# Completion tracking of the four x row-tile loads at the kernel's start, and the waits of TensorE and ScalarE on them

A Trainium2 kernel in raw Bass, reviewed for correctness before it was run.

## The reference

~~~python
import jax, jax.numpy as jnp
from jax import lax
import numpy as np
import math
D_MODEL = 1024
BATCH = 1
SEQ = 512
DEPTH = 1
HEAD_DIM = 64
N_HEADS = D_MODEL // HEAD_DIM
N_HEADS_A = N_HEADS // 2
N_HEADS_B = N_HEADS - N_HEADS_A
DILATED_CONFIGS = ((128, 1), (512, 4), (2048, 16))
BLOCK = 128
KV_RANK = D_MODEL // 8
IDX_HEADS = 8
IDX_DIM = 64
IDX_SCALE = (IDX_HEADS * IDX_DIM) ** -0.5
TOPK_MAX = 256
D_FF = -(-8 * D_MODEL // (3 * 256)) * 256
EPS = 1e-6
SPLITS = (N_HEADS_A * HEAD_DIM, N_HEADS_A * HEAD_DIM, N_HEADS_A * HEAD_DIM,
          N_HEADS_B * HEAD_DIM, KV_RANK,
          IDX_HEADS * IDX_DIM, IDX_DIM, IDX_HEADS)
D_IN = sum(SPLITS)
def rmsnorm(x, g):
    xf = x.astype(jnp.float32)
    y = xf * lax.rsqrt(jnp.mean(xf * xf, axis=-1, keepdims=True) + EPS)
    return (y * g.astype(jnp.float32)).astype(x.dtype)
def alibi_slopes():
    s = 2.0 ** (-8.0 * (np.arange(N_HEADS, dtype=np.float32) + 1.0) / N_HEADS)
    return jnp.asarray(s[0::2], jnp.float32), jnp.asarray(s[1::2], jnp.float32)
def dilated_branch(q, k, v, window, dilation, slopes):
    bsz, seq, nh, hd = q.shape
    n = seq // dilation
    nb = -(-n // BLOCK)
    n_pad = nb * BLOCK
    w_res = window // dilation
    assert w_res <= BLOCK
    g = bsz * dilation
    def to_res(a):
        a = a.reshape(bsz, n, dilation, nh, hd).transpose(0, 2, 3, 1, 4).reshape(g, nh, n, hd)
        return jnp.pad(a, ((0, 0), (0, 0), (0, n_pad - n), (0, 0)))
    qr, kr, vr = to_res(q), to_res(k), to_res(v)
    def band(a):
        cur = a.reshape(g, nh, nb, BLOCK, hd)
        prev = jnp.pad(a, ((0, 0), (0, 0), (BLOCK, 0), (0, 0)))[:, :, :n_pad].reshape(g, nh, nb, BLOCK, hd)
        return jnp.concatenate([prev, cur], axis=3)
    kb, vb = band(kr), band(vr)
    qb = qr.reshape(g, nh, nb, BLOCK, hd)
    s = jnp.einsum('ghnqd,ghnkd->ghnqk', qb, kb).astype(jnp.float32) * (hd ** -0.5)
    dist = np.arange(BLOCK)[:, None] - np.arange(2 * BLOCK)[None, :] + BLOCK
    key_pos = np.arange(nb)[:, None] * BLOCK - BLOCK + np.arange(2 * BLOCK)[None, :]
    mask = ((dist >= 0) & (dist <= w_res))[None] & (key_pos >= 0)[:, None, :]
    bias = -slopes[:, None, None] * jnp.asarray(dist * dilation, jnp.float32)[None]
    s = jnp.where(mask[None, None], s + bias[None, :, None], -jnp.inf)
    m = jnp.max(s, axis=-1, keepdims=True)
    p = jnp.exp(s - m)
    l = jnp.sum(p, axis=-1, keepdims=True)
    o = jnp.einsum('ghnqk,ghnkd->ghnqd', (p / l).astype(v.dtype), vb)
    lse = (m + jnp.log(l))[..., 0]
    o = o.reshape(g, nh, n_pad, hd)[:, :, :n].reshape(bsz, dilation, nh, n, hd)
    o = o.transpose(0, 3, 1, 2, 4).reshape(bsz, seq, nh, hd)
    lse = lse.reshape(g, nh, n_pad)[:, :, :n].reshape(bsz, dilation, nh, n)
    lse = lse.transpose(0, 3, 1, 2).reshape(bsz, seq, nh)
    return o, lse
def dilated_mixture(q, k, v, slopes):
    outs, lses = [], []
    for window, dilation in DILATED_CONFIGS:
        o, lse = dilated_branch(q, k, v, window, dilation, slopes)
        outs.append(o.astype(jnp.float32))
        lses.append(lse)
    alpha = jax.nn.softmax(jnp.stack(lses, 0), axis=0)
    out = jnp.sum(alpha[..., None] * jnp.stack(outs, 0), axis=0)
    return out.astype(q.dtype)
def sparse_attention(q_idx, k_idx, w_idx, q_lat, c_kv, slopes):
    bsz, seq = c_kv.shape[0], c_kv.shape[1]
    nb = seq // BLOCK
    topk = min(TOPK_MAX, seq // 4)
    s_pos = jnp.arange(seq)
    k_idx_f = k_idx.astype(jnp.float32)
    def block_fn(i):
        start = i * BLOCK
        qi = lax.dynamic_slice_in_dim(q_idx, start, BLOCK, axis=1).astype(jnp.float32)
        wi = lax.dynamic_slice_in_dim(w_idx, start, BLOCK, axis=1).astype(jnp.float32)
        ql = lax.dynamic_slice_in_dim(q_lat, start, BLOCK, axis=1)
        t_pos = start + jnp.arange(BLOCK)
        logits = jnp.einsum('bqhd,bkd->bqhk', qi, k_idx_f)
        score = jnp.einsum('bqh,bqhk->bqk', wi, jax.nn.relu(logits))
        score = jnp.where(s_pos[None, None, :] <= t_pos[None, :, None], score, -jnp.inf)
        _, idx = lax.top_k(score, topk)
        c_sel = jax.vmap(lambda cb, ib: cb[ib])(c_kv, idx)
        s = jnp.einsum('bqhr,bqkr->bhqk', ql, c_sel).astype(jnp.float32) * (HEAD_DIM ** -0.5)
        dist = (t_pos[None, :, None] - idx).astype(jnp.float32)
        s = s - slopes[None, :, None, None] * dist[:, None]
        s = jnp.where((idx <= t_pos[None, :, None])[:, None], s, -jnp.inf)
        p = jax.nn.softmax(s, axis=-1)
        return jnp.einsum('bhqk,bqkr->bqhr', p.astype(c_sel.dtype), c_sel)
    o = lax.map(block_fn, jnp.arange(nb))
    return o.transpose(1, 0, 2, 3, 4).reshape(bsz, seq, o.shape[3], o.shape[4])
def first_inputs(seed: int = 0) -> dict:
    key = jax.random.key(seed)
    ks = jax.random.split(key, 16)
    f32 = jnp.float32
    nrm = lambda k, shape, scale: jax.random.normal(k, shape, f32) * scale
    return {
        "x": nrm(ks[0], (BATCH, SEQ, D_MODEL), 1.0),
        "c": nrm(ks[1], (BATCH, D_MODEL), 1.0),
        "w_ada": nrm(ks[2], (DEPTH, D_MODEL, 6 * D_MODEL), 0.5 * D_MODEL ** -0.5),
        "b_ada": nrm(ks[3], (DEPTH, 6 * D_MODEL), 0.01),
        "g_attn": 1.0 + nrm(ks[4], (DEPTH, D_MODEL), 0.02),
        "w_in": nrm(ks[5], (DEPTH, D_MODEL, D_IN), D_MODEL ** -0.5),
        "kv_norm_g": 1.0 + nrm(ks[6], (DEPTH, KV_RANK), 0.02),
        "w_uk": nrm(ks[7], (DEPTH, N_HEADS_B, HEAD_DIM, KV_RANK), HEAD_DIM ** -0.5),
        "w_uv": nrm(ks[8], (DEPTH, N_HEADS_B, KV_RANK, HEAD_DIM), KV_RANK ** -0.5),
        "w_out": nrm(ks[9], (DEPTH, D_MODEL, D_MODEL), D_MODEL ** -0.5),
        "g_ffn": 1.0 + nrm(ks[10], (DEPTH, D_MODEL), 0.02),
        "w_gu": nrm(ks[11], (DEPTH, D_MODEL, 2 * D_FF), D_MODEL ** -0.5),
        "w_down": nrm(ks[12], (DEPTH, D_FF, D_MODEL), D_FF ** -0.5),
        "g_final": 1.0 + nrm(ks[13], (D_MODEL,), 0.02),
    }
def first_block(x, c, w_ada, b_ada, g_attn, w_in, kv_norm_g, w_uk, w_uv, w_out, g_ffn, w_gu, w_down, g_final):
    bsz, seq, _ = x.shape
    slopes_a, slopes_b = alibi_slopes()
    offsets = [int(o) for o in np.cumsum(SPLITS)[:-1]]
    c_act = jax.nn.silu(c)
    for l in range(DEPTH):
        mod = c_act @ w_ada[l] + b_ada[l]
        sh1, sc1, ga1, sh2, sc2, ga2 = [m[:, None, :] for m in jnp.split(mod, 6, axis=-1)]
        h = rmsnorm(x, g_attn[l]) * (1.0 + sc1) + sh1
        proj = h @ w_in[l]
        qa, ka, va, qb, ckv, qi, ki, wi = jnp.split(proj, offsets, axis=-1)
        shp_a = (bsz, seq, N_HEADS_A, HEAD_DIM)
        out_a = dilated_mixture(qa.reshape(shp_a), ka.reshape(shp_a), va.reshape(shp_a), slopes_a)
        ckv = rmsnorm(ckv, kv_norm_g[l])
        q_lat = jnp.einsum('bthd,hdr->bthr', qb.reshape(bsz, seq, N_HEADS_B, HEAD_DIM), w_uk[l])
        o_lat = sparse_attention(qi.reshape(bsz, seq, IDX_HEADS, IDX_DIM), ki, wi * IDX_SCALE,
                                 q_lat, ckv, slopes_b)
        out_b = jnp.einsum('bthr,hrd->bthd', o_lat, w_uv[l])
        mixed = jnp.concatenate([out_a.reshape(bsz, seq, -1), out_b.reshape(bsz, seq, -1)], axis=-1)
        x = x + ga1 * (mixed @ w_out[l])
        h2 = rmsnorm(x, g_ffn[l]) * (1.0 + sc2) + sh2
        gate, up = jnp.split(h2 @ w_gu[l], 2, axis=-1)
        x = x + ga2 * ((jax.nn.silu(gate) * up) @ w_down[l])
    return rmsnorm(x, g_final)
D_MIX = 2 * D_MODEL
D_CONV = D_MIX // 2
D_LRU = D_MIX - D_CONV
CONV_GROUPS = 8
LRU_HEADS = 8
LRU_HEAD_DIM = D_LRU // LRU_HEADS
CONV_KERNEL = 31
SHORT_CONV = 4
LRU_C = 8.0
D_IN_2 = 3 * D_CONV + 2 * D_LRU
def rmsnorm_2(x, g):
    xf = x.astype(jnp.float32)
    y = xf * lax.rsqrt(jnp.mean(xf * xf, axis=-1, keepdims=True) + EPS)
    return (y * g.astype(jnp.float32)).astype(x.dtype)
def layernorm(x, g, b):
    xf = x.astype(jnp.float32)
    mu = jnp.mean(xf, axis=-1, keepdims=True)
    var = jnp.mean(jnp.square(xf - mu), axis=-1, keepdims=True)
    y = (xf - mu) * lax.rsqrt(var + EPS)
    return (y * g.astype(jnp.float32) + b.astype(jnp.float32)).astype(x.dtype)
def causal_depthwise_conv(v, w, b):
    k, ch = w.shape
    y = lax.conv_general_dilated(
        v, w.astype(v.dtype)[:, None, :], window_strides=(1,),
        padding=[(k - 1, 0)], dimension_numbers=("NWC", "WIO", "NWC"),
        feature_group_count=ch)
    return y + b.astype(v.dtype)
def linear_scan(a, bx):
    def step(h, inp):
        a_t, b_t = inp
        h = a_t * h + b_t
        return h, h
    h0 = jnp.zeros((a.shape[0], a.shape[2]), jnp.float32)
    _, hs = lax.scan(step, h0, (jnp.swapaxes(a, 0, 1), jnp.swapaxes(bx, 0, 1)))
    return jnp.swapaxes(hs, 0, 1)
def second_inputs(seed: int = 0) -> dict:
    key = jax.random.key(seed)
    ks = jax.random.split(key, 24)
    f32 = jnp.float32
    nrm = lambda k, s, sc: (jax.random.normal(k, s, f32) * sc)
    x = jax.random.normal(ks[0], (BATCH, SEQ, D_MODEL), f32)
    c = jax.random.normal(ks[1], (BATCH, D_MODEL), f32)
    norm_g = 1.0 + nrm(ks[2], (DEPTH, D_MODEL), 0.05)
    mod_w = nrm(ks[3], (DEPTH, D_MODEL, 3 * D_MODEL), 0.5 * D_MODEL ** -0.5)
    mod_b = nrm(ks[4], (DEPTH, 3 * D_MODEL), 0.02)
    w_in = nrm(ks[5], (DEPTH, D_MODEL, D_IN_2), D_MODEL ** -0.5)
    dw_w = nrm(ks[6], (DEPTH, CONV_KERNEL, D_CONV), CONV_KERNEL ** -0.5)
    dw_b = nrm(ks[7], (DEPTH, D_CONV), 0.02)
    cln_g = 1.0 + nrm(ks[8], (DEPTH, D_CONV), 0.05)
    cln_b = nrm(ks[9], (DEPTH, D_CONV), 0.02)
    pw2_w = nrm(ks[10], (DEPTH, D_CONV, D_CONV), D_CONV ** -0.5)
    pw2_b = nrm(ks[11], (DEPTH, D_CONV), 0.02)
    sc_w = nrm(ks[12], (DEPTH, SHORT_CONV, D_LRU), SHORT_CONV ** -0.5)
    sc_b = nrm(ks[13], (DEPTH, D_LRU), 0.02)
    wr = nrm(ks[14], (DEPTH, LRU_HEADS, LRU_HEAD_DIM, LRU_HEAD_DIM), LRU_HEAD_DIM ** -0.5)
    br = nrm(ks[15], (DEPTH, D_LRU), 0.02)
    wi = nrm(ks[16], (DEPTH, LRU_HEADS, LRU_HEAD_DIM, LRU_HEAD_DIM), LRU_HEAD_DIM ** -0.5)
    bi = nrm(ks[17], (DEPTH, D_LRU), 0.02)
    a0 = jax.random.uniform(ks[18], (DEPTH, D_LRU), f32, 0.9, 0.999)
    s = a0 ** (1.0 / LRU_C)
    lam = jnp.log(s) - jnp.log1p(-s)
    w_out = nrm(ks[19], (DEPTH, D_MIX, D_MODEL), D_MIX ** -0.5)
    final_g = 1.0 + nrm(ks[20], (D_MODEL,), 0.05)
    return {"x": x, "c": c, "norm_g": norm_g, "mod_w": mod_w, "mod_b": mod_b,
            "w_in": w_in, "dw_w": dw_w, "dw_b": dw_b, "cln_g": cln_g, "cln_b": cln_b,
            "pw2_w": pw2_w, "pw2_b": pw2_b, "sc_w": sc_w, "sc_b": sc_b,
            "wr": wr, "br": br, "wi": wi, "bi": bi, "lam": lam,
            "w_out": w_out, "final_g": final_g}
def second_block(x, c, norm_g, mod_w, mod_b, w_in, dw_w, dw_b, cln_g, cln_b,
              pw2_w, pw2_b, sc_w, sc_b, wr, br, wi, bi, lam, w_out, final_g):
    bsz, seq, _ = x.shape
    c_act = jax.nn.silu(c)
    for l in range(DEPTH):
        mod = c_act @ mod_w[l] + mod_b[l]
        shift, scale, gate = jnp.split(mod, 3, axis=-1)
        h = rmsnorm_2(x, norm_g[l]) * (1.0 + scale[:, None, :]) + shift[:, None, :]
        u = h @ w_in[l]
        cv, cg, cs, lx, ls = jnp.split(
            u, [D_CONV, 2 * D_CONV, 3 * D_CONV, 3 * D_CONV + D_LRU], axis=-1)
        v = cv * jax.nn.sigmoid(cg)
        v = causal_depthwise_conv(v, dw_w[l], dw_b[l])
        v = jax.nn.silu(layernorm(v, cln_g[l], cln_b[l]))
        v = v @ pw2_w[l] + pw2_b[l]
        y_conv = v * jax.nn.silu(cs)
        xs = causal_depthwise_conv(lx, sc_w[l], sc_b[l])
        xh = xs.reshape(bsz, seq, LRU_HEADS, LRU_HEAD_DIM)
        r = jax.nn.sigmoid(jnp.einsum("bshd,hde->bshe", xh, wr[l]).reshape(bsz, seq, D_LRU) + br[l])
        i = jax.nn.sigmoid(jnp.einsum("bshd,hde->bshe", xh, wi[l]).reshape(bsz, seq, D_LRU) + bi[l])
        log_a = (-LRU_C * r.astype(jnp.float32)
                 * jax.nn.softplus(-lam[l].astype(jnp.float32)))
        a = jnp.exp(log_a)
        mult = jnp.sqrt(-jnp.expm1(2.0 * log_a))
        bx = mult * (i * xs).astype(jnp.float32)
        hs = linear_scan(a, bx).astype(x.dtype)
        y_lru = hs * jax.nn.silu(ls)
        y = jnp.concatenate([y_conv, y_lru], axis=-1) @ w_out[l]
        x = x + (1.0 + gate[:, None, :]) * y
    return rmsnorm_2(x, final_g)
def setup_inputs(seed=0):
    out = dict(first_inputs(seed))
    for name, value in second_inputs(seed + 1).items():
        if name != "x":
            out[name + "_2"] = value
    return out
def reference(
    x, c, w_ada, b_ada, g_attn, w_in, kv_norm_g, w_uk, w_uv, w_out, g_ffn, w_gu, w_down,
    g_final, c_2, norm_g_2, mod_w_2, mod_b_2, w_in_2, dw_w_2, dw_b_2, cln_g_2, cln_b_2, pw2_w_2,
    pw2_b_2, sc_w_2, sc_b_2, wr_2, br_2, wi_2, bi_2, lam_2, w_out_2, final_g_2,
):
    x = first_block(
        x, c, w_ada, b_ada, g_attn, w_in, kv_norm_g, w_uk, w_uv, w_out, g_ffn, w_gu, w_down,
        g_final,
    )
    return second_block(
        x, c_2, norm_g_2, mod_w_2, mod_b_2, w_in_2, dw_w_2, dw_b_2, cln_g_2, cln_b_2, pw2_w_2,
        pw2_b_2, sc_w_2, sc_b_2, wr_2, br_2, wi_2, bi_2, lam_2, w_out_2, final_g_2,
    )
_drawn_inputs = setup_inputs
def setup_inputs(seed=0):
    import zlib
    import numpy as np
    out = dict(_drawn_inputs(seed))
    spreads = {}
    factors = {'b_ada': 3.321,
     'g_attn': 3.475,
     'kv_norm_g': 8.0,
     'g_ffn': 8.0,
     'dw_b_2': 6.475,
     'cln_g_2': 3.789,
     'cln_b_2': 8.0,
     'pw2_b_2': 7.011,
     'br_2': 46.048,
     'bi_2': 8.0}
    for name, (base, spread) in spreads.items():
        noise = np.random.default_rng([zlib.crc32(name.encode()), seed]).standard_normal(out[name].shape)
        drawn = base * np.exp(spread * noise) if base else spread * noise
        out[name] = __import__('jax').numpy.asarray(drawn.astype(out[name].dtype))
    for name, factor in factors.items():
        out[name] = (out[name] * factor).astype(out[name].dtype)
    return out
~~~

## The kernel before

This version failed with a semaphore race:

~~~text
SemaphoreRace: Activation (I-4756) waits for semaphore $104 x_loaded >= 16, which can be met by SP (I-160) (incremented it to 16) and also by SP (I-163) (incremented it to 64): on hardware the wait may pass after either.
~~~

Parts that the change does not touch are left out, as marked.

~~~python
from contextlib import ExitStack
import concourse.bass as bass
from concourse import mybir
F32 = mybir.dt.float32
F32R = mybir.dt.float32r
ALU = mybir.AluOpType
ACT = mybir.ActivationFunctionType
P = 128
T = 512
TT = T // P
D = 1024
KD = D // P
D_FF = 2816
KF = D_FF // P
HD = 64
NH = 8
TOPK = 128
EPS = 1e-6
BIG = 1.0e30
NCOL = 256
CONV = 31
SHORT = 4
PADV, PADL = CONV - 1, SHORT - 1
QSCALE = -(HD ** -0.5)
IDX_SCALE = (8 * 64) ** -0.5
W_IN_COLS = [2304, 2048, 2560, 1536, 1792, 0, 256, 512, 768, 1024, 1280]
N_IN = len(W_IN_COLS)
C_OUT = N_IN
C_GU = C_OUT + 4
C_DOWN = C_GU + 2 * (D_FF // NCOL)
C_IN2 = C_DOWN + 12
C_LRU = C_IN2 + 20
C_PW2 = C_LRU + 4
C_OUT2 = C_PW2 + 4
C_END = C_OUT2 + 4
ADA1, ADA2 = 24, 12
ADA_FIRST = 8
ADA_WINDOW = {0: 3, 1: 3, 2: 3, 3: 0, 4: 2, 5: 2}
ADA_AFTER = {2: 0, 3: 1, 4: 2, 5: 1, 6: 2, 7: 1, 8: 2, 9: 1, 10: 1, 11: 1, 12: 1}
ADA_ATT = ADA_FIRST + sum(ADA_WINDOW.values())
ADA_LOOP = ADA_ATT + 4
ADA_PAIRS = ((0, 4), (1, 5), (2, 6), (3, 7))
ADA_PE = [c for pair in ADA_PAIRS for c in pair]
ADA_BUF = [0, 2, 5, 7, 1, 4, 6, 8] + [n % 4 for n in range(ADA_ATT - ADA_FIRST)] + [0, 1, 0, 1]
ITEMS = [(kind, h, i) for kind in "AB" for h in range(NH) for i in range(TT)]
PAIRS = [(i, h) for i in range(1, TT) for h in range(NH)]
PAIRS_PER_TILE = 4
ADA_ORD = {c: n for n, c in enumerate(c for c in range(ADA1 + ADA2) if c not in ADA_PE)}
ADA_DVE = ADA_ORD[ADA_LOOP]
ADA_ACC = [o % 4 if o < ADA_ORD[ADA_ATT] else o % 2 for o in range(ADA_DVE)]
ADA_ITEMS = KD + 1
LRU_SLOT = 10
MEAN_AFTER, VAR_AFTER, SPREAD_AFTER = 1, 3, 4
LN_CHUNKS = (3,)
RES_AT = (3, 5, 7)
WARM = 4
TAPS_V, TAPS_LX, TAPS_BEFORE = 31, 16, 26
TAPS_A, TAPS_B = (10, 10, 10, 10), (10, 10, 10, 18)
VECS = [("b_ada", 48), ("mod_b_2", 24), ("g_attn", 8), ("g_ffn", 8), ("g_final", 8), ("norm_g_2", 8),
        ("final_g_2", 8), ("cln_g_2", 8), ("cln_b_2", 8), ("pw2_b_2", 8), ("sc_b_2", 8), ("dw_b_2", 8),
        ("br_2", 8), ("bi_2", 8), ("lam_2", 8), ("sc_w_2", 32), ("pad", 48), ("dw_w_2", 248)]
VROW = {}
# ... lines 63 to 66 left out
NVEC_DMAS = len(VECS) - 1 + 1
SETS = 8
def build(nc, a, out):
    with ExitStack() as ctx:
# ... lines 71 to 80 left out
        def sem(name):
            return ctx.enter_context(nc.semaphore(name))
# ... lines 83 to 110 left out
        causal, _ = fixed("causal_sb", [P, 2, P])
        ada_bufs = [fixed(f"ada_stage{b}", [P, KD, NCOL])[0] for b in range(2)]
        ada_acc = [fixed(f"ada_acc{b}", [P, 2, NCOL])[0] for b in range(2)]
        qaT, at_qa = fixed("qaT", [P, 4, T])
        kaT, at_ka = fixed("kaT", [P, 4, T])
        va, at_va = fixed("va", [P, TT, T])
        qbT, at_qb = fixed("qbT", [P, 4, T])
        x_nat, _ = fixed("x_nat", [P, TT, D], at=at_qa)
        at_score = offset[0]
        score = [None] + [fixed(f"score{i}", [P, P * (i + 1)])[0] for i in range(1, TT)]
        work = [None] + [fixed(f"work{i}", [P, P * (i + 1)])[0] for i in range(1, TT)]
        probs = tmp[2:4] + [fixed(f"probs{b}", [P, T], at=at_score + 2048 * b)[0] for b in range(2)]
        top8 = [None] + [fixed(f"top8_{i}", [P, 8])[0] for i in range(1, TT)]
        qiT, at_qi = fixed("qiT", [P, 4, T])
        qlatT = [fixed(f"qlatT{b}", [P, T], at=at_qi + 2048 * b)[0] for b in range(2)]
        olat = [fixed(f"olat{b}", [P, T], at=at_qi + 2048 * (2 + b))[0] for b in range(2)]
        kiT, at_ki = fixed("kiT", [P, T])
        ckv, at_ckv = fixed("ckv", [P, TT, P])
        ckvT, _ = fixed("ckvT", [P, T])
        wuk, _ = fixed("wuk", [P, 4, P])
        wuv, at_wuv = fixed("wuv", [P, NH, HD])
        probsT, at_probsT = map(list, zip(*[fixed(f"probsT{b}", [P, TT, P]) for b in range(2)]))
        ada_acc += [fixed(f"ada_acc{b + 2}", [P, 2, NCOL], at=at_probsT[b])[0] for b in range(2)]
        probsT.append(fixed("probsT2", [P, TT, P], at=at_ki)[0])
        comb, at_comb = zip(*[fixed(f"comb{b}", [P, T]) for b in range(2)])
        relu = [fixed(f"relu{b}", [P, T], at=at_comb[b])[0] for b in range(2)]
        table = [fixed(f"table{b}", [P, T])[0] for b in range(2)]
        kvg, _ = fixed("kvg", [P, P])
        for b, at in enumerate((at_va, at_ka, at_qb, at_qi, at_score, at_ki, at_probsT[0]), start=2):
            ada_bufs.append(fixed(f"ada_stage{b}", [P, KD, NCOL], at=at)[0])
        ada_stage = [ada_bufs[b] for b in ADA_BUF]
        x_sq, _ = fixed("x_squared", [P, D], at=at_lo)
        ada_row = [ada_acc[o % 2][:, o // 2 % 2, :] for o in range(4)]
        wiT, _ = fixed("wiT", [P, T], at=at_comb[0])
        vrow, _ = fixed("vrow", [P, 4, P], at=at_wuv)
        offset[0] = region
        ff_hi, _ = fixed("ff_hi", [P, KF, T], F32R)
        ff_lo, _ = fixed("ff_lo", [P, KF, T], F32R)
        ada2_stage, _ = fixed("ada2_stage", [P, KD, NCOL])
        ada2_acc, _ = fixed("ada2_acc", [P, NCOL])
        offset[0] = region
        v_pad, at_v = fixed("v_pad", [P, KD, PADV + T])
        l_pad, at_l = fixed("l_pad", [P, KD, PADL + 1 + T])
        conv, at_conv = fixed("conv", [P, KD, T])
        lgate, at_lgate = fixed("lgate", [P, KD, T])
        cgate, _ = fixed("cgate", [P, KD, T])
        wr, _ = fixed("wr_sb", [P, 8, P])
        wi, _ = fixed("wi2_sb", [P, 8, P])
        decay = [fixed(f"decay{m}", [P, T])[0] for m in range(2)]
        hidden = [fixed("hidden0", [P, T])[0], rstd]
        lru_hi, _ = fixed("lru_hi", [P, KD, T], F32R, at=at_lgate)
        lru_lo, _ = fixed("lru_lo", [P, KD, PADL + 1 + T], F32R, at=at_l)
        ln_hi, _ = fixed("ln_hi", [P, KD, T], F32R, at=at_v)
        ln_lo, _ = fixed("ln_lo", [P, KD, T], F32R, at=at_conv)
        o_nat, _ = fixed("o_nat", [P, TT, D], at=at_v)
        bank = [ctx.enter_context(nc.psum_tensor(f"bank{b}", [P, 512], F32)) for b in range(8)]
        def col(name, j):
            c = VROW[name] + j
            return vcol[:, c:c + 1]
        def modc(j):
            return mod[:, j:j + 1]
        SH1, SC1, GA1, SH2, SC2, GA2, SH3, SC3, GA3 = (KD * j for j in range(9))
        s_c = sem("c_loaded")
        s_ident = sem("ident_loaded")
        s_const = sem("constants_loaded")
        s_vec = sem("vector_rows_loaded")
        s_x = sem("x_loaded")
        s_late = sem("head_weights_loaded")
        s_lruw = sem("lru_weights_loaded")
        s_stage = [sem(f"w_stage_loaded{b}") for b in range(2)]
        s_hi = sem("w_hi_ready")
        s_lo = sem("w_lo_ready")
        s_wused = sem("w_used")
        s_ada = [sem(f"ada_loaded{b}") for b in range(9)]
        s_adadir = sem("ada_rows_summed")
        s_rowsb = sem("ada_rows_copied")
        s_rowmm = sem("ada_rows_turned")
        s_mod1 = sem("first_mod_ready")
        s_adaloop = sem("ada_loop_loaded")
        s_adastep = sem("ada_step")
        s_adaacc = sem("ada_acc_ready")
        s_adamm = sem("ada_acc_used")
        s_mod = sem("mod_ready")
        s_set = sem("dve_set")
        s_cact = sem("c_act_ready")
        s_vt = sem("vectors_turned")
        s_vcol = sem("vcol_ready")
        s_xt = sem("x_turned")
        s_xTr = sem("xT_ready")
        s_xTo = sem("xT_odd_ready")
        s_xsq = sem("x_squared")
        s_sq = sem("squares_ready")
        s_sqused = sem("squares_used")
        s_gsq = sem("gained_squares_ready")
        s_gsqused = sem("gained_squares_added")
        s_col = sem("column_sums_ready")
        s_mq = sem("second_mean_square_ready")
        s_diag = sem("diagonal_ready")
        s_diag1 = sem("second_diagonal_ready")
        s_spread = sem("rstd_spread")
        s_spread1 = sem("second_rstd_spread")
        s_colstep = sem("column_step")
        s_csum = sem("conv_added_up")
        s_sd = sem("deviation_ready")
        s_u = sem("scaled_ready")
        s_ahi = sem("act_hi_ready")
        s_alo = sem("act_lo_ready")
        s_acc = sem("in_acc_ready")
        s_free = sem("in_acc_free")
        s_ckv = sem("ckv_steps")
        s_ckvsd = sem("ckv_deviation")
        s_ckvt = sem("ckv_turned")
        s_ckvn = sem("ckv_by_token")
        s_ckvT = sem("ckvT_ready")
        s_wiT = sem("indexer_weights_turned")
        s_wi = sem("indexer_weights_ready")
        s_lg = sem("logits_ready")
        s_relu = sem("relu_ready")
        s_score = sem("score_added")
        s_top = sem("topk_step")
        s_tab = sem("table_ready")
        s_tabm = sem("table_made")
        s_comb = sem("comb_ready")
        s_s = sem("scores_ready")
        s_min = sem("min_ready")
        s_exp = sem("exp_ready")
        s_inv = sem("expinv_ready")
        s_norm = sem("probs_ready")
        s_t = sem("probs_turned")
        s_pt = sem("probsT_ready")
        s_pv = sem("pv_done")
        s_ql = sem("qlat_ready")
        s_qlT = sem("qlatT_copied")
# ... lines 244 to 274 left out
        s_lhi = sem("lru_hi_ready")
        s_llo = sem("lru_lo_ready")
        s_mean = sem("mean_sum")
        s_mu = sem("mean_ready")
        s_cen = sem("centred")
        s_lnu = sem("ln_scaled")
        s_lns = sem("ln_silu")
        s_lnhi = sem("ln_hi_ready")
        s_lnlo = sem("ln_lo_ready")
        s_pacc = sem("pw2_acc_ready")
        s_yc = sem("y_conv_ready")
        s_ychi = sem("yc_hi_ready")
        s_yclo = sem("yc_lo_ready")
        s_lam = sem("lam_step")
        s_lama = sem("lam_act")
        s_ot = sem("out_turned")
        s_on = sem("out_copied")
        s_out = sem("out_stored")
        block = ctx.enter_context(nc.Block())
        def vec_parts():
            parts = []
            for name, n in VECS:
                if name == "pad":
                    continue
                src = a[name].rearrange("(r c) -> r c", c=P)
                r0, done = VROW[name], 0
                while done < n:
                    tile, row = divmod(r0 + done, P)
                    m = min(n - done, P - row)
                    parts.append((vrow[row:row + m, tile, :], src[done:done + m, :]))
                    done += m
            assert len(parts) == NVEC_DMAS
            return parts
        def ada_use(c):
            return ADA_BUF[:c + 1].count(ADA_BUF[c])
        def ada_wait(engine, c):
            engine.wait_ge(s_ada[ADA_BUF[c]], 16 * ada_use(c))
        def w_cols(w, k0, kn, c0):
            return w.rearrange("(k p) c -> p k c", p=P)[:, k0:k0 + kn, bass.ds(c0, NCOL)]
        @block.sync
        def _(sp):
            def w_dma(n, src, half=None):
                b = n % 2 if half is None else half[0]
                if half is None:
                    if n >= 2:
                        sp.wait_ge(s_lo, n - 1)
                else:
                    sp.wait_ge(s_lo, n - 1)
                kn, cn = src.shape[1], src.shape[2]
                sp.dma_start(w_stage[b][:, 0:kn, 0:cn], src).then_inc(s_stage[b], 16)
            def ada_dma(c):
                if ada_use(c) > 1:
                    last = max(o for o in range(c) if ADA_BUF[o] == ADA_BUF[c])
                    if last in ADA_PE:
                        sp.wait_ge(s_adadir, ADA_PE.index(last) + 1)
                    else:
                        sp.wait_ge(s_adaacc, ADA_ORD[last] + 1)
                elif ADA_BUF[c] == 3:
                    sp.wait_ge(s_xt, KD)
                w, j = (a["w_ada"], c) if c < ADA1 else (a["mod_w_2"], c - ADA1)
                src = w.rearrange("(p t) c -> p t c", t=KD)[:, :, j * NCOL:(j + 1) * NCOL]
                sp.dma_start(ada_stage[c][:], src).then_inc(s_ada[ADA_BUF[c]], 16)
            sp.dma_start(c_sb[:, 0, :], a["c"].rearrange("o (p t) -> (o p) t", t=KD)).then_inc(s_c, 16)
            sp.dma_start(c_sb[:, 1, :], a["c_2"].rearrange("o (p t) -> (o p) t", t=KD)).then_inc(s_c, 16)
            sp.dma_start(ident[:], a["ident"]).then_inc(s_ident, 16)
            for t in range(TT):
                sp.dma_start(x_nat[:, t, :], a["x"][t * P:(t + 1) * P, :]).then_inc(s_x, 16)
            def w_in_dma(n):
                c0 = W_IN_COLS[n]
                cn = min(NCOL, a["w_in"].shape[1] - c0)
                w_dma(n, a["w_in"].rearrange("(k p) c -> p k c", p=P)[:, :, c0:c0 + cn])
            w_in_dma(0)
            ada_dma(ADA_PE[0])
            ada_dma(ADA_PE[1])
            w_in_dma(1)
            for c in ADA_PE[2:]:
                ada_dma(c)
            ada_dma(ADA_FIRST)
            ada_dma(ADA_FIRST + 1)
            sp.dma_start(dist[:], a["dist"]).then_inc(s_const, 16)
            sp.dma_start(maskA[:], a["maskA"]).then_inc(s_const, 16)
            sp.dma_start(causal[:], a["causal"]).then_inc(s_const, 16)
            sp.dma_start(kvg[:], a["kv_norm_g"].to_broadcast([P, P])).then_inc(s_const, 16)
            ada_dma(ADA_FIRST + 2)
            ada_dma(ADA_FIRST + 3)
            c = ADA_FIRST + 4
            w_in_dma(2)
            w_in_dma(3)
            for n in range(N_IN - 4):
                if n < len(ADA_WINDOW) - 1:
                    end = ADA_FIRST + sum(ADA_WINDOW[m] for m in range(n + 2))
                    for c in range(c, end):
                        ada_dma(c)
                    c = end
                if n == 3:
                    sp.wait_ge(s_vt, 1)
                    sp.wait_ge(s_adadir, ADA_FIRST)
                    sp.dma_start(wuk[:], a["w_uk"].rearrange("(g e) d r -> (e d) g r", e=2)).then_inc(s_late, 16)
                    sp.dma_start(wuv[:], a["w_uv"].rearrange("h r d -> r h d")).then_inc(s_late, 16)
                w_in_dma(n + 4)
            w_dma(C_OUT, w_cols(a["w_out"], 0, KD, 0))
            w_dma(C_OUT + 1, w_cols(a["w_out"], 0, KD, NCOL))
            for c in range(ADA_ATT, ADA_LOOP):
                ada_dma(c)
            w_dma(C_OUT + 2, w_cols(a["w_out"], 0, KD, 2 * NCOL))
            w_dma(C_OUT + 3, w_cols(a["w_out"], 0, KD, 3 * NCOL))
            def stream(n0, steps, srcs, first=0):
                per = len(srcs)
                with sp.Fori(first, first + steps) as j:
                    for q, src in enumerate(srcs):
                        w_dma(j * per + (n0 + q - first * per), src(j), half=((n0 + q) % 2,))
            sp.wait_ge(s_res, 1)
            with sp.Fori(2, KF // 2 + 2) as j:
                w_dma(j * 2 + (C_GU - 4), w_cols(a["w_gu"], 0, KD, j * NCOL - 2 * NCOL), half=(C_GU % 2,))
                w_dma(j * 2 + (C_GU - 3), w_cols(a["w_gu"], 0, KD, j * NCOL + (D_FF - 2 * NCOL)), half=((C_GU + 1) % 2,))
                sp.wait_ge(s_adaacc, j + (ADA_DVE - 2))
                sp.dma_start(ada2_stage[:], a["mod_w_2"].rearrange("(p t) c -> p t c", t=KD)[
                    :, :, bass.ds(j * NCOL + (ADA_LOOP - ADA1 - 2) * NCOL, NCOL)]).then_inc(s_adaloop, 16)
            groups = [(0, 8), (8, 8), (16, 6)]
            stream(C_DOWN, 2, [lambda j, m=m, g=g: w_cols(a["w_down"], g[0], g[1], j * 2 * NCOL + m * NCOL)
                               for m in range(2) for g in groups])
            stream(C_IN2, 4, [lambda j: w_cols(a["w_in_2"], 0, KD, j * NCOL + (D - NCOL)),
                              lambda j: w_cols(a["w_in_2"], 0, KD, j * NCOL - NCOL)], first=1)
            for g in range(2):
                if g == 0:
                    sp.wait_ge(s_res, 2 * KD)
                sp.dma_start((wr, wi)[g][:], a[("wr_2", "wi_2")[g]].rearrange("h d e -> d h e")).then_inc(s_lruw, 16)
            for part in (3, 4, 2):
                n0 = C_IN2 + 8 + 4 * (3, 4, 2).index(part)
                stream(n0, 2, [lambda j, q=q, part=part: w_cols(a["w_in_2"], 0, KD, j * 2 * NCOL + part * D + q * NCOL)
                               for q in range(2)])
            stream(C_LRU, 2, [lambda j, q=q: w_cols(a["w_out_2"], KD, KD, j * 2 * NCOL + q * NCOL) for q in range(2)])
            stream(C_PW2, 2, [lambda j, q=q: w_cols(a["pw2_w_2"], 0, KD, j * 2 * NCOL + q * NCOL) for q in range(2)])
            stream(C_OUT2, 2, [lambda j, q=q: w_cols(a["w_out_2"], 0, KD, j * 2 * NCOL + q * NCOL) for q in range(2)])
            for s in range(2 * TT):
                half, t = divmod(s, TT)
                cols = slice(half * D // 2, (half + 1) * D // 2)
                sp.wait_ge(s_on, s + 1)
                sp.dma_start(out[t * P:(t + 1) * P, cols], o_nat[:, t, cols]).then_inc(s_out, 16)
            sp.wait_ge(s_out, 16 * 2 * TT)
        @block.gpsimd
        def _(pool):
# ... lines 417 to 481 left out
        def _(pe):
# ... lines 483 to 502 left out
                        mm = pe.matmul(dst, wl, act_hi[:, k, :], start=False, stop=(k == KD - 1))
                        if k == KD - 1:
                            mm.then_inc(ready, 1)
            def tile_tokens(dst, b, cols, t, wait=None):
                ts = slice(t * P, (t + 1) * P)
                for k in range(KD):
                    if wait:
                        wait(k)
                    ah, al = act_hi[:, k, ts], act_lo[:, k, ts]
                    pe.matmul(dst, ah, w_hi[b][:, k, cols], start=(k == 0), stop=False)
                    pe.matmul(dst, ah, w_lo[b][:, k, cols], start=False, stop=False)
                    mm = pe.matmul(dst, al, w_hi[b][:, k, cols], start=False, stop=(k == KD - 1))
                return mm
            norms = [0]
            def column_sums(more=None):
                norms[0] += 1
                pe.wait_ge(s_sqused, (KD - 1) * norms[0])
                if more is not None:
                    pe.wait_ge(s_gsqused, KD - 1)
                for g, src in enumerate((rstd, more) if more is not None else (rstd,)):
                    for t in range(TT):
                        mm = pe.matmul(bank[4][:, g * TT + t:g * TT + t + 1], src[:, t * P:(t + 1) * P], ones[:, 0:1],
                                       start=True, stop=True)
                mm.then_inc(s_col, 1)
                keep_warm(WARM // 2)
            def keep_warm(count):
                for _ in range(count):
                    pe.matmul(bank[6][:, 0:P], ones[:], ones[:], start=True, stop=True)
            def spread(more=None):
                pe.wait_ge(s_diag, TT * (norms[0] + 1))
                mm = pe.matmul(bank[4][:], ones[:], rstd[:], start=True, stop=True).then_inc(s_spread, 1)
                if more is not None:
                    pe.wait_ge(s_diag1, TT)
                    pe.matmul(bank[5][:], ones[:], more[:], start=True, stop=True).then_inc(s_spread1, 1)
                keep_warm(WARM)
            def ada_products(c, bank=bank[7]):
                o = ADA_ORD[c]
                pe.wait_ge(s_adaacc, o + 1)
                for m in range(2):
                    mm = pe.matmul(bank[:, 2 * c + m:2 * c + m + 1],
                                   ada_acc[ADA_ACC[o]][:, 0, m * P:(m + 1) * P], ones[:, 0:1], start=True, stop=True)
                mm.then_inc(s_adamm, 1)
            def ada_rows(o):
                c = ADA_PE[o]
                ada_wait(pe, c)
                if o >= 2:
                    pe.wait_ge(s_rowsb, o - 1)
                for t in range(KD):
                    r = 32 * (t % 4)
                    mm = pe.matmul(bank[5 + o % 2][r:r + 1, 0:NCOL], c_act[:, 0, t:t + 1], ada_stage[c][:, t, :],
                                   start=(t < 4), stop=(t >= 4))
                mm.then_inc(s_adadir, 1)
            def ada_turn(o):
                pe.wait_ge(s_rowsb, o + 1)
                for m in range(2):
                    c = 2 * ADA_PE[o] + m
                    mm = pe.matmul(bank[7][:, c:c + 1], ada_row[o % 4][:, m * P:(m + 1) * P], fourths[:],
                                   start=True, stop=True)
                mm.then_inc(s_rowmm, 1)
            def ada_pair(j):
                ada_rows(2 * j)
                ada_rows(2 * j + 1)
                ada_turn(2 * j)
                ada_turn(2 * j + 1)
            pe.wait_ge(s_set, SETS)
            pe.wait_ge(s_ident, 16)
            pe.wait_ge(s_x, 16 * TT)
            for k in range(KD):
                if k >= 4:
                    pe.wait_ge(s_xTr if k % 2 == 0 else s_xTo, (k - 4) // 2 + 1)
                for t in range(TT):
                    mm = pe.transpose(bank[k % 4][:, t * P:(t + 1) * P], x_nat[:, t, k * P:(k + 1) * P], ident[:])
                mm.then_inc(s_xt, 1)
            pe.wait_ge(s_diag, TT)
            pe.matmul(bank[4][:], ones[:], rstd[:], start=True, stop=True).then_inc(s_spread, 1)
            pe.wait_ge(s_vec, 16 * NVEC_DMAS)
            for q, rows in enumerate(VROWS):
                mm = pe.transpose(bank[6][:, q * P:q * P + rows], vrow[0:rows, q, :], ident[0:rows, 0:rows])
            mm.then_inc(s_vt, 1)
            pe.wait_ge(s_vcol, 3)
            pe.wait_ge(s_cact, 1)
            ada_pair(0)
            hi = lambda k: act_hi[:, k, :]
            lo = lambda k: act_lo[:, k, :]
            t_acc = [0]
            def acc_bank():
                if t_acc[0] >= 4:
                    pe.wait_ge(s_free, t_acc[0] - 3 + (t_acc[0] - 4 >= 5))
                b = bank[t_acc[0] % 4]
                t_acc[0] += 1
                return b
            pairs = list(enumerate(PAIRS))
            def logits():
                for _ in range(PAIRS_PER_TILE):
                    if not pairs:
                        return
                    s, (i, h) = pairs.pop(0)
                    if s == 0:
                        pe.wait_ge(s_free, 7)
                        pe.wait_ge(s_wi, 1)
                    if s >= 2:
                        pe.wait_ge(s_relu, s - 1)
                    half = slice(HD * (h % 2), HD * (h % 2) + HD)
                    n = P * (i + 1)
                    pe.matmul(bank[4 + s % 2][:, 0:n], qiT[half, h // 2, i * P:(i + 1) * P], kiT[half, 0:n],
                              start=True, stop=True).then_inc(s_lg, 1)
            ada_at = [ADA_FIRST]
            def ada_next(count):
                for _ in range(count):
                    ada_products(ada_at[0])
                    ada_at[0] += 1
            for n in range(N_IN):
                chunk_ready(n)
                b = n % 2
                if n == 0:
                    chunk_ready(1)
                    dst = [acc_bank()[:] for _ in range(4)]
                    for j in range(len(ADA_PAIRS)):
                        if j + 1 < len(ADA_PAIRS):
                            ada_pair(j + 1)
                        abreast([(dst[0], 0, slice(0, P), s_acc), (dst[1], 0, slice(P, 2 * P), s_wused),
                                 (dst[2], 1, slice(P, 2 * P), s_acc), (dst[3], 1, slice(0, P), s_wused)], 0, (2 * j, 2 * j + 1))
                elif n == 1:
                    ada_next(ADA_AFTER[2])
                    ada_next(ADA_AFTER[3])
                elif n >= 9:
                    for tp in range(2):
                        dst = acc_bank()
                        for t in (2 * tp, 2 * tp + 1):
                            mm = tile_tokens(dst[:, (t % 2) * NCOL:(t % 2 + 1) * NCOL], b, slice(0, NCOL), t)
                        mm.then_inc((s_acc, s_wused)[tp], 1)
                else:
                    for m in range(2):
# ... lines 636 to 660 left out
            O_BANK, T_BANK = (7, 1), (6, 0)
# ... lines 662 to 764 left out
            RES = [0]
# ... lines 766 to 841 left out
                            pe.matmul(bank[4 + 2 * (k % 2) + g][:], (wr, wi)[g][:, k, :], tmp[k % 2][:],
                                      start=True, stop=True).then_inc(s_gmm, 1)
            def residual_tile(n0, t, rhs_hi, rhs_lo, free, ready):
                n = n0 + t // 2
                if t % 2 == 0:
                    pe.wait_ge(s_lo, n + 1)
                free(t)
                tile(bank[t % 4][:], n % 2, slice((t % 2) * P, (t % 2 + 1) * P), KD, rhs_hi, rhs_lo,
                     wait=ready if t == 0 else None).then_inc((s_racc, s_wused)[t % 2], 1)
            def lru_ready(k):
                pe.wait_ge(s_lhi, k + 1)
                pe.wait_ge(s_llo, k + 1)
            for t in range(KD):
                residual_tile(C_LRU, t, lambda k: lru_hi[:, k, :], lambda k: lru_lo[:, k, 0:T],
                              lambda t: pe.wait_ge(*((s_gate, 3 * KD - 3 + t) if t < 4 else (s_res, 2 * KD + t - 3))),
                              lru_ready)
                if t == MEAN_AFTER:
                    pe.wait_ge(s_csum, KD - 1)
                    pe.wait_ge(s_r, KD)
                    pe.wait_ge(s_i, KD)
                    pe.matmul(bank[5][:], ones[:], tmp[3][:], start=True, stop=True).then_inc(s_mean, 1)
                if t == VAR_AFTER:
                    column_sums()
                if t == SPREAD_AFTER:
                    spread()
            pe.wait_ge(s_res, 3 * KD - 4)
            with pe.Fori(0, 2) as j:
                for q in range(2):
                    b = (C_PW2 + q) % 2
                    pe.wait_ge(s_lo, j * 2 + (C_PW2 + q + 1))
                    for m in range(2):
                        pe.wait_ge(s_res, 3 * KD - 3 + 2 * q + m)
                        pe.wait_ge(s_yc, j * 4 + (2 * q + m + 1))
                        tile(bank[2 * q + m][:], b, slice(m * P, (m + 1) * P), KD,
                             lambda k: ln_hi[:, k, :], lambda k: ln_lo[:, k, :],
                             wait=(lambda k: pe.wait_ge(s_lnlo, k + 1)) if (q, m) == (0, 0) else None).then_inc((s_pacc, s_wused)[m], 1)
            for t in range(KD):
                residual_tile(C_OUT2, t, hi, lo,
                              lambda t: pe.wait_ge(*((s_yc, 4 + 4 + t + 1) if t < 4 else (s_res, 3 * KD + t - 3))),
                              lambda k: pe.wait_ge(s_yclo, k + 1))
            column_sums()
            spread()
            pe.wait_ge(s_res, 4 * KD)
            for s in range(2 * TT):
                half, t = divmod(s, TT)
                if t == 0:
                    pe.wait_ge(s_xf, (half + 1) * KD // 2)
                if s >= 4:
                    pe.wait_ge(s_on, s - 3)
                for q in range(4):
                    k = 4 * half + q
                    mm = pe.transpose(bank[s % 4][:, q * P:(q + 1) * P], xT[:, k, t * P:(t + 1) * P], ident[:])
                mm.then_inc(s_ot, 1)
        @block.scalar
        def _(act):
            def hi_part(n, b, half):
                act.wait_ge(s_stage[b], half * 16 + 16)
                if not isinstance(n, int) or n >= 2:
                    act.wait_ge(s_wused, n - 1)
                nc.scalar.activation(w_hi[b][:], w_stage[b][:], ACT.Copy).then_inc(s_hi, 1)
            act.wait_ge(s_c, 32)
            nc.scalar.activation(c_act[:], c_sb[:], ACT.Silu).then_inc(s_cact, 1)
            for n, (dst, src) in enumerate(vec_parts()):
                nc.scalar.dma_start(dst, src).then_inc(s_vec, 16)
            act.wait_ge(s_set, SETS)
            for t in range(TT):
                act.wait_ge(s_x, 16 * (t + 1))
                nc.scalar.activation(x_sq[:], x_nat[:, t, :], ACT.Square, accum_out=cols[:, 7, t:t + 1]).then_inc(s_xsq, 1)
            act.wait_ge(s_xsq, TT)
            nc.scalar.activation(cols[:, 0, :], cols[:, 7, :], ACT.Sqrt, bias=eps[:, 0:1], scale=1.0 / D).then_inc(s_sd, 1)
            for k in range(0, KD, 2):
                act.wait_ge(s_xt, k + 1)
                nc.scalar.activation(xT[:, k, :], bank[k % 4][:], ACT.Copy).then_inc(s_xTr, 1)
            act.wait_ge(s_vt, 1)
            nc.scalar.activation(vcol[:, 0:208], bank[6][:, 0:208], ACT.Copy).then_inc(s_vcol, 1)
            nc.scalar.activation(vcol[:, 256:504], bank[6][:, 256:504], ACT.Copy).then_inc(s_vcol, 1)
            norms = [0]
            def squares(ready, src=None, gains=None, between=None):
                norms[0] += 1
                j = norms[0]
                nc.scalar.activation(nothing[:, 4:5], eps[:, 0:1], ACT.Sqrt)
                for k in range(KD):
                    ready(k)
                    if k >= 3:
                        act.wait_ge(s_sqused, (KD - 1) * (j - 1) + k - 2)
                    nc.scalar.activation((tmp[k % 2] if k else rstd)[:], (src or xT)[:, k, :], ACT.Square).then_inc(s_sq, 1)
                    if gains:
                        if k >= 2:
                            act.wait_ge(s_gsqused, k - 1)
                        nc.scalar.activation(tmp[3 if k else 2][:], xT[:, k, :], ACT.Square, scale=col(gains, k)).then_inc(s_gsq, 1)
                if between:
                    between()
                act.wait_ge(s_col, j)
                nc.scalar.activation(cols[:, 0, :], bank[4][:, 0:TT], ACT.Sqrt, bias=eps[:, 0:1], scale=1.0 / D).then_inc(s_sd, 1)
                if gains:
                    act.wait_ge(s_mq, 1)
                    nc.scalar.activation(cols[:, 4, :], cols[:, 3, :], ACT.Sqrt, bias=eps[:, 0:1], scale=1.0 / D).then_inc(s_sd, 1)
            splits = [0]
            def act_hi_parts(shift):
                j = splits[0]
                splits[0] += 1
                for k in range(KD):
                    act.wait_ge(s_u, KD * j + k + 1)
                    nc.scalar.activation(act_hi[:, k, :], tmp[k % 2][:], ACT.Identity, bias=modc(shift + k)).then_inc(s_ahi, 1)
            hi_part(0, 0, 0)
            hi_part(1, 1, 0)
            splits[0] += 1
            for j in range(len(ADA_PAIRS)):
                for o in (2 * j, 2 * j + 1):
                    act.wait_ge(s_adadir, o + 1)
                    if o >= 4:
                        act.wait_ge(s_rowmm, o - 3)
                    nc.scalar.activation(ada_row[o % 4], bank[5 + o % 2][:, 0:NCOL], ACT.Copy).then_inc(s_rowsb, 1)
                act.wait_ge(s_mod1, 2 * j + 2)
                for k in (2 * j, 2 * j + 1):
                    act.wait_ge(s_u, k + 1)
                    nc.scalar.activation(act_hi[:, k, :], tmp[k % 2][:], ACT.Identity, bias=modc(SH1 + k)).then_inc(s_ahi, 1)
            tiles = [0]
            firsts = [0]
            def arrived(n, last):
                if last:
                    act.wait_ge(s_wused, n + 1)
                else:
                    firsts[0] += 1
                    act.wait_ge(s_acc, firsts[0])
            def take(n, last, dst, src, scale=1.0):
                t = tiles[0]
                arrived(n, last)
                i = nc.scalar.activation(dst, src(bank[t % 4]), ACT.Copy, scale=scale)
                tiles[0] += 1
                return i
            whole = lambda b: b[:]
            pairs = list(enumerate(PAIRS))
# ... lines 975 to 1033 left out
            O_BANK, T_BANK = (7, 1), (6, 0)
# ... lines 1035 to 1196 left out
        def _(dve):
            V = nc.vector
# ... lines 1199 to 1392 left out
            O_BANK, T_BANK = (7, 1), (6, 0)
# ... lines 1394 to 1490 left out
            L = lambda r: lam_t[:, r, :]
# ... lines 1492 to 1640 left out
VROWS = (128, 80, 128, 120)
NCONST = 4
CKV_STEPS = 2 * TT + 1
TOP_STEPS = 3 + (TOPK // 8) * 6 + 6
LAM_STEPS = 12
N_IN_TILES = 22
_INS = ["x", "c", "w_ada", "b_ada", "g_attn", "w_in", "kv_norm_g", "w_uk", "w_uv", "w_out", "g_ffn", "w_gu",
# ... lines 1648 to 1650 left out
_OUT = (1, T, D)
def kernel(**inputs):
# ... lines 1653 to 1676 left out
    for name, v in tables.items():
        arrays[f"in_{name}"] = v
        aps[name] = nc.dram_tensor(f"in_{name}", v.shape, F32, kind="ExternalInput").ap()
    out = nc.dram_tensor("out_0", (T, D), F32, kind="ExternalOutput").ap()
# ... lines 1681 to 1684 left out
~~~

## The change

The four row tiles of `x` arrive in `x_nat` by four DMAs. Each DMA now signals its own semaphore `s_x[t]`, so that ScalarE can square and sum tile `t` as soon as that tile has landed. TensorE, which transposes from all four tiles, waits for every one of the four. The rest of the two-block kernel stays as it was.

~~~diff
--- before.py
+++ after.py
@@ -173,9 +173,9 @@
         s_c = sem("c_loaded")
         s_ident = sem("ident_loaded")
         s_const = sem("constants_loaded")
         s_vec = sem("vector_rows_loaded")
-        s_x = sem("x_loaded")
+        s_x = [sem(f"x_loaded{t}") for t in range(TT)]
         s_late = sem("head_weights_loaded")
         s_lruw = sem("lru_weights_loaded")
         s_stage = [sem(f"w_stage_loaded{b}") for b in range(2)]
         s_hi = sem("w_hi_ready")
@@ -337,9 +337,9 @@
             sp.dma_start(c_sb[:, 0, :], a["c"].rearrange("o (p t) -> (o p) t", t=KD)).then_inc(s_c, 16)
             sp.dma_start(c_sb[:, 1, :], a["c_2"].rearrange("o (p t) -> (o p) t", t=KD)).then_inc(s_c, 16)
             sp.dma_start(ident[:], a["ident"]).then_inc(s_ident, 16)
             for t in range(TT):
-                sp.dma_start(x_nat[:, t, :], a["x"][t * P:(t + 1) * P, :]).then_inc(s_x, 16)
+                sp.dma_start(x_nat[:, t, :], a["x"][t * P:(t + 1) * P, :]).then_inc(s_x[t], 16)
             def w_in_dma(n):
                 c0 = W_IN_COLS[n]
                 cn = min(NCOL, a["w_in"].shape[1] - c0)
                 w_dma(n, a["w_in"].rearrange("(k p) c -> p k c", p=P)[:, :, c0:c0 + cn])
@@ -565,9 +565,10 @@
                 ada_turn(2 * j)
                 ada_turn(2 * j + 1)
             pe.wait_ge(s_set, SETS)
             pe.wait_ge(s_ident, 16)
-            pe.wait_ge(s_x, 16 * TT)
+            for t in range(TT):
+                pe.wait_ge(s_x[t], 16)
             for k in range(KD):
                 if k >= 4:
                     pe.wait_ge(s_xTr if k % 2 == 0 else s_xTo, (k - 4) // 2 + 1)
                 for t in range(TT):
@@ -904,9 +905,9 @@
             for n, (dst, src) in enumerate(vec_parts()):
                 nc.scalar.dma_start(dst, src).then_inc(s_vec, 16)
             act.wait_ge(s_set, SETS)
             for t in range(TT):
-                act.wait_ge(s_x, 16 * (t + 1))
+                act.wait_ge(s_x[t], 16)
                 nc.scalar.activation(x_sq[:], x_nat[:, t, :], ACT.Square, accum_out=cols[:, 7, t:t + 1]).then_inc(s_xsq, 1)
             act.wait_ge(s_xsq, TT)
             nc.scalar.activation(cols[:, 0, :], cols[:, 7, :], ACT.Sqrt, bias=eps[:, 0:1], scale=1.0 / D).then_inc(s_sd, 1)
             for k in range(0, KD, 2):
~~~

## The check

The check is the build for the chip, then a run in the instruction-level simulator with its race detector on. The run must end, and the outputs must be finite and agree with the reference within bounds. The ways it can end:

A. it passes
B. a data race: two accesses to the same memory (SBUF, PSUM or DRAM) that nothing orders, a PSUM bank conflict among them
C. a semaphore race: a wait that different increments can meet, or an increment or clear that is not ordered with a wait and can change what the wait sees
D. deadlock or hang: instructions wait on each other for ever, whether the build finds the cycle, the simulator stops, or the run times out
E. NaN or inf turns up in an output or on the way
F. wrong values: finite, but they differ from the reference by more than the check allows
G. a read of memory that was never written or still holds another tile's data, or an access out of bounds
H. the build refuses the kernel: no space, an operand or instruction that the hardware rules do not allow, or a check of the builder such as low-precision accumulation
I. the chip stops the program with an error

## The review, before the run

**The reported race.** Before, four DMAs raised one counter and ScalarE waited for 16, 32, 48 and 64 in turn. Trainium skill page "DMA: Bandwidth & Descriptors" says DMAs on one queue do not finish in order and that each +16 is made of per-engine parts. A count of 16 therefore did not prove that tile 0 was in.

Now `.then_inc(s_x[t], 16)` gives each counter one producer and one final value. ScalarE waits `act.wait_ge(s_x[t], 16)` directly before it reads `x_nat[:, t, :]`. TensorE waits on all four before its first transpose. No partial sum can meet either wait.

**Leftover uses of the name.** `s_x` is now a list, so a scalar use elsewhere would break the build. The load, TensorE and ScalarE are converted. VectorE appears to get x only through the transposed banks (`s_xt`, `s_xTo`). Its code and GpSimd's are partly out of view.

**Semaphore budget.** `x_loaded` was $104 and the fifth declared, so numbering appears to begin at $100. About 98 semaphores are visible and 31 lines are hidden, so roughly 130 become 133. That ends near $233, below 256.

**x_nat reuse.** `x_nat` is 16 KiB over `qaT` and `kaT`. Ada buffer 3 sits on `kaT`, and its first DMA waits `s_xt >= KD`. Transposes k=4 and k=6 wait on `s_xTr`. ScalarE raises that only after `act.wait_ge(s_xsq, TT)`, so the squares' reads are finished too. `qaT` is written only after the projections. Safe.

**x_sq scratch.** ScalarE writes it four times and nothing visible reads it. The alias at `at_lo` looks like a low-part buffer filled only after the first norm. `cols[:, 7, :]` is read back after `s_xsq >= 4`, which covers the same-engine read-after-write. `eps` is covered by `s_set`.

**Banks 0 to 3.** Transpose k=4..7 waits for the copy of k-4: xTr 1, xTo 1, xTr 2, xTo 2. The first projection follows `s_vcol >= 3`. Two of those increments come from ScalarE after its four even copies. The odd copies are ordered in hidden VectorE code.

**First spread.** `s_diag >= TT` precedes the first matmul into bank 4. Later spreads use `TT * (norms[0] + 1)`, so the second asks for 8. The counts agree.

**Progress.** ScalarE's first `s_sd` needs only the `c` and x loads and the memsets. TensorE's later transposes need ScalarE's and VectorE's copies, which need of TensorE only earlier transposes. SP's wait on `s_xt` comes after all x loads are issued. There is no cycle, and four waits instead of one add none.

**Other shared DMA counters.**
- `s_c` is waited at 32 for two loads, `s_vec` at `16 * NVEC_DMAS`, and `s_out` at its total.
- `s_stage[b]` has one load in flight: `w_dma` waits `s_lo >= n - 1`, after the earlier chunk on that half was split.
- `s_ada[b]` is reissued only after `s_adadir` or `s_adaacc` shows the last use.
- `s_adaloop` is held by `s_adaacc` in the same way.
- `s_const` (four loads), `s_late` and `s_lruw` (two each) have hidden waits. If one waits for 16 and then 32, the same report returns. `NCONST = 4` suggests a full-total wait for the first.

**Bank 7 in the ada pairs.** `ada_turn(2j+2)` waits for `s_rowsb >= 2j+3`. ScalarE raises that only after `s_mod1 >= 2j+2`, so the earlier read of the bank appears to be ordered before the write.

**Numerics.** The change moves no data. Square with accumulation, then Sqrt at scale 1/D with eps, matches the norm.

**Least trust.** The hidden waits on `s_late` and `s_lruw`, and everything after the first norm. The previous report concerned the kernel's very start, so it says little about the rest. In its favour, the old TensorE wait and the other visible shared load counters use full totals or have one load in flight. The per-tile ScalarE wait was the exception.

A 0.65, B 0.08, C 0.11, D 0.03, E 0.02, F 0.06, G 0.02, H 0.02, I 0.01.

Forecast: A.

## The result

The version failed with a data race.

~~~text
RaceCondition: Single-core race (core 0)
WRITE(x_squared_132) without proper synchronization with prior op WRITE(x_squared_132) which is Activation instruction #20, but this WRITE is only synchronized with Activation instructions through #0.
Prior Instruction I-4759 : ACT Activation wait:S[x_loaded0]>=16 out=[dt.float32@x_squared_132_set:[[1024, 128], [1, 1024]], dt.float32@norm_columns_74_set+28:[[32, 128], [1, 1]]] in=[dt.float32@x_nat_91_set:[[4096, 128], [1, 1024]], 0, 1, 0] func=ActivationFunctionType.Square  update:S[x_squared]++1
Current Instruction I-4761 : ACT Activation wait:S[x_loaded1]>=16 out=[dt.float32@x_squared_132_set:[[1024, 128], [1, 1024]], dt.float32@norm_columns_74_set+29:[[32, 128], [1, 1]]] in=[dt.float32@x_nat_91_set+1024:[[4096, 128], [1, 1024]], 0, 1, 0] func=ActivationFunctionType.Square  update:S[x_squared]++1
~~~

## The repair

A later version passed the same check. Against the failing version:

~~~diff
--- before.py
+++ after.py
@@ -133,19 +133,19 @@
         ada_acc += [fixed(f"ada_acc{b + 2}", [P, 2, NCOL], at=at_probsT[b])[0] for b in range(2)]
         probsT.append(fixed("probsT2", [P, TT, P], at=at_ki)[0])
         comb, at_comb = zip(*[fixed(f"comb{b}", [P, T]) for b in range(2)])
         relu = [fixed(f"relu{b}", [P, T], at=at_comb[b])[0] for b in range(2)]
         table = [fixed(f"table{b}", [P, T])[0] for b in range(2)]
         kvg, _ = fixed("kvg", [P, P])
         for b, at in enumerate((at_va, at_ka, at_qb, at_qi, at_score, at_ki, at_probsT[0]), start=2):
             ada_bufs.append(fixed(f"ada_stage{b}", [P, KD, NCOL], at=at)[0])
         ada_stage = [ada_bufs[b] for b in ADA_BUF]
-        x_sq, _ = fixed("x_squared", [P, D], at=at_lo)
+        x_sq, _ = fixed("x_squared", [P, TT, D], at=at_lo)
         ada_row = [ada_acc[o % 2][:, o // 2 % 2, :] for o in range(4)]
         wiT, _ = fixed("wiT", [P, T], at=at_comb[0])
         vrow, _ = fixed("vrow", [P, 4, P], at=at_wuv)
         offset[0] = region
         ff_hi, _ = fixed("ff_hi", [P, KF, T], F32R)
         ff_lo, _ = fixed("ff_lo", [P, KF, T], F32R)
         ada2_stage, _ = fixed("ada2_stage", [P, KD, NCOL])
         ada2_acc, _ = fixed("ada2_acc", [P, NCOL])
         offset[0] = region
@@ -901,19 +901,19 @@
                     act.wait_ge(s_wused, n - 1)
                 nc.scalar.activation(w_hi[b][:], w_stage[b][:], ACT.Copy).then_inc(s_hi, 1)
             act.wait_ge(s_c, 32)
             nc.scalar.activation(c_act[:], c_sb[:], ACT.Silu).then_inc(s_cact, 1)
             for n, (dst, src) in enumerate(vec_parts()):
                 nc.scalar.dma_start(dst, src).then_inc(s_vec, 16)
             act.wait_ge(s_set, SETS)
             for t in range(TT):
                 act.wait_ge(s_x[t], 16)
-                nc.scalar.activation(x_sq[:], x_nat[:, t, :], ACT.Square, accum_out=cols[:, 7, t:t + 1]).then_inc(s_xsq, 1)
+                nc.scalar.activation(x_sq[:, t, :], x_nat[:, t, :], ACT.Square, accum_out=cols[:, 7, t:t + 1]).then_inc(s_xsq, 1)
             act.wait_ge(s_xsq, TT)
             nc.scalar.activation(cols[:, 0, :], cols[:, 7, :], ACT.Sqrt, bias=eps[:, 0:1], scale=1.0 / D).then_inc(s_sd, 1)
             for k in range(0, KD, 2):
                 act.wait_ge(s_xt, k + 1)
                 nc.scalar.activation(xT[:, k, :], bank[k % 4][:], ACT.Copy).then_inc(s_xTr, 1)
             act.wait_ge(s_vt, 1)
             nc.scalar.activation(vcol[:, 0:208], bank[6][:, 0:208], ACT.Copy).then_inc(s_vcol, 1)
             nc.scalar.activation(vcol[:, 256:504], bank[6][:, 256:504], ACT.Copy).then_inc(s_vcol, 1)
             norms = [0]
~~~

## Which parts matter

Each of these was run through the same check:

- only the part of the repair at lines 142 to 142 (from `x_sq, _ = fixed("x_squared", [P, D], at=at_lo)`) of the failing version: was refused by the build ("AssertionError: activation free size mismatch: AP[0] has 4096 elements per partition, AP[1] has 1024 elements per partition /   line 1682, in kernel: build(nc, aps, out) /   line 896, in build: @block.scalar")
- only the part of the repair at lines 910 to 910 (from `nc.scalar.activation(x_sq[:], x_nat[:, t, :], ACT.Square, accum_out=co`) of the failing version: was refused by the build ("IndexError: too many indices for AP: access pattern is 2-dimensional, but 3 were indexed /   line 1682, in kernel: build(nc, aps, out) /   line 896, in build: @block.scalar")

## Why

**The fault.** Four ScalarE squares write one scratch buffer, and no wait orders the writes against each other. `x_sq` was declared once as `x_sq, _ = fixed("x_squared", [P, D], at=at_lo)`. The loop runs for t = 0..3 and each trip executes `nc.scalar.activation(x_sq[:], x_nat[:, t, :], ACT.Square, accum_out=cols[:, 7, t:t + 1]).then_inc(s_xsq, 1)`. The output `x_sq[:]` does not depend on `t`.

**What each trip waits for.** The only wait inside the loop is `act.wait_ge(s_x[t], 16)`. That counter is raised by SP's load of tile `t`, and SP waits for no ScalarE instruction before it issues that load. The wait proves that the tile has landed. It says nothing about the previous square. The one wait that does, `act.wait_ge(s_xsq, TT)`, stands after the loop.

**How the message comes about.** I-4759 waits on `x_loaded0`, reads `x_nat` from its start and writes `norm_columns` at +28, so it is t = 0. I-4761 waits on `x_loaded1`, reads at +1024 and writes at +29, so it is t = 1. The two accumulator columns differ. The `x_squared` outputs are identical: `[[1024, 128], [1, 1024]]`. The checker does not take ScalarE's program order as completion here. By its account the later write is ordered only after ScalarE instructions up to #0, while the earlier write is #20. It therefore reports two unordered writes.

**The change did not create this.** The same four writes stood in the version before, with waits on SP's counter only. That version's report named I-4756, waiting for `x_loaded >= 16`, which is the t = 0 trip. TensorE's single wait became four, so three instructions were added ahead, and 4756 + 3 = 4759 fits the same instruction. The semaphore race was met at the first trip. The data race needs a second one, so the earlier report came first and hid it.

**The repair.** `x_sq` becomes `[P, TT, D]`, and trip `t` writes `x_sq[:, t, :]`. The four outputs no longer share a byte, so the missing order no longer matters. This removes the conflict rather than silencing the check. The buffer grows from 4 KiB to 16 KiB per partition, still at `at_lo`, and the passing run shows that the check found no new clash there.

Both lines of the diff are needed, and the runs of parts decide it. With only the larger declaration, the output has 4096 elements against 1024 and the build refuses. With only the indexed write, the buffer has two dimensions and three indices are refused. The repair has no other line.

**Another cure, not run.** Placing `act.wait_ge(s_xsq, t)` before the square of trip `t` would order each write after the one before. It keeps the small buffer and costs a completion wait per tile.

**Not settled.** How the report numbers ScalarE's instructions is not shown. Nor is the layout behind `at_lo`.

## On a chip

Probably only the checker objects: the sum that is wanted goes to a separate column per trip, and no line shown reads `x_sq`, so the order of the four writes would not change a result. Successive squares can indeed be in flight together, since Trainium skill page "ScalarE: Activation LUTs" gives an overlap of about 93 ns for back-to-back ACTIVATEs. The harmlessness rests on the printed code; no run on a chip is shown.

## The review in hindsight

The review reached the right buffer and closed it too early: "ScalarE writes it four times and nothing visible reads it." It asked whether a reader could see wrong data and whether the alias at `at_lo` clashed, but not whether the four writes were ordered among themselves. It assumed that repeated writes by one engine need no ordering when the contents are thrown away. The check's list names two accesses to the same memory that nothing orders, and here two writes are such a pair.

The same paragraph gave the rule it needed, for another buffer: `s_xsq >= 4` "covers the same-engine read-after-write" on `cols[:, 7, :]`. If a same-engine read needs that semaphore, the same question was due for the writes to `x_sq[:]`.

The printed loop answers it. Each trip waits on `s_x[t]`, raised by a DMA that depends on no square, and `s_xsq` is waited on only after the last trip. Four identical outputs with no ScalarE count between them show the race before any run.

The place named for least trust was the hidden waits and "everything after the first norm", while the fault lay in the loop that the diff itself touched. B was given 0.08. The finding that the semaphore race was cured agrees with the new report.

## What to carry to other kernels

When a loop on ScalarE writes the same scratch output every trip, look for a completion count between the trips, even if nobody reads the scratch: this checker took neither ScalarE's program order nor an unrelated DMA wait as order between two writes. The case does not show this for every engine: TensorE's `keep_warm` rewrites `bank[6][:, 0:P]` with no wait between its matmuls, and the repair, which left it alone, passed. An accumulator column per trip does not excuse the shared main output; give each trip its own slice. After curing a reported race, trace the same loop into its second trip, because the first report can hide a fault that was already there.
